# Transformer block with forgetting and stick-breaking attention and gated convolutional feed-forward

A Trainium2 kernel in Tile, and a series of changes to it. Each change is traced through the code, then its result is given.

The kernel normalises 1040 tokens, 16 of them meta tokens, and runs 16 attention heads: eight with a softmax and a forget gate (`b == 0`) and eight with stick-breaking weights (`b == 1`). For each head `weights_of` builds one 128-row block of weights at a time, with TensorE scores in PSUM tile `ps` and VectorE, ScalarE and GpSimd turning them into `pr`; `attention` transposes `pr` and multiplies it by the values. Most matrix products split their fp32 operands into a high and a low F32R part. Gate projections are parked in the DRAM tiles `gd`, attention outputs in `od`; a later phase merges them, normalises, and runs the convolutional feed-forward in groups. Tile derives every semaphore from the reads and writes of the tiles, and pools opened and closed through `ExitStack` reuse the memory.

## The inputs

The reference program's inputs, by name, type and shape:

~~~text
x: float32 [1, 1024, 1024]
meta_tokens: float32 [16, 1024]
norm_gains: float32 [1, 4, 1024]
w_in: float32 [1, 1024, 5128]
b_forget: float32 [1, 8]
w_o_fox: float32 [1, 512, 1024]
w_o_sb: float32 [1, 512, 1024]
w_out: float32 [1, 1024, 1024]
w_up: float32 [1, 1024, 5632]
conv_w: float32 [1, 3, 5632]
conv_b: float32 [1, 5632]
w_down: float32 [1, 2816, 1024]
~~~

## The kernel

This version passes the check below.

~~~python
from contextlib import ExitStack, nullcontext
import numpy as np
import concourse.bass as bass
import concourse.tile as tile
from concourse import mybir
from concourse._compat import with_exitstack
F32 = mybir.dt.float32
F32R = mybir.dt.float32r
BF16 = mybir.dt.bfloat16
AF = mybir.ActivationFunctionType
ALU = mybir.AluOpType
AX = mybir.AxisListType
PSUM = bass.MemoryType.PSUM
DRAM = bass.MemoryType.DRAM
P = 128
D = 1024
KT = 8
NM = 16
NX = 1024
L = NM + NX
A0 = 14
NA = L - A0
NH = 8
DH = 64
DFF = 2816
NK = DFF // P
EPS = 1e-6
BIG = 1e30
GROUPS = [4, 4, 4, 4, 6]
CW = 3 * P + 48
LATE = 8
def cuts(n, most):
    k = -(-n // most)
    w = -(-n // k)
    w += w % 2
    return [(a, min(a + w, n)) for a in range(0, n, w)]
PCS = [(0, 260), (260, 650), (650, L)]
PCA = [(0, 342), (342, 684), (684, NA)]
@with_exitstack
def block_kernel(ctx, tc, xa, xb, wqk, wv, wf, bfg, wg, wo, wout, wup, wdn, gains, conv, cst, out):
    nc = tc.nc
    def f(ap):
        return ap.bitcast(F32)
    cp = ctx.enter_context(tc.tile_pool(name="cst", bufs=1))
    dr = ctx.enter_context(tc.tile_pool(name="dr", bufs=1, space=DRAM))
    wp = ctx.enter_context(tc.tile_pool(name="w", bufs=2))
    pl = ctx.enter_context(tc.tile_pool(name="pl", bufs=2, space=PSUM))
    gn = cp.tile([P, 4, KT], F32, name="gn")
    nc.sync.dma_start(gn, gains)
    eps = cp.tile([P, 1], F32, name="eps")
    nc.vector.memset(eps, EPS)
    one1 = cp.tile([P, 1], F32, name="one1")
    nc.vector.memset(one1, 1.0)
    warm = cp.tile([P, 1], F32, name="warm")
    nc.scalar.activation(warm, one1, AF.Sqrt, bias=eps)
    cs = cp.tile([P, CW], F32, name="cs")
    ident = cs[:, 0:P]
    mean1 = cs[:, 3 * P : 3 * P + 1]
    bmask = cs[:, 3 * P + 8 : 3 * P + 16]
    minim = cs[0:2, 3 * P + 16 : 3 * P + 48]
    cb = cp.tile([P, 2 * NK, 4], F32, name="cb")
    bfs = cp.tile([NH, 1], F32, name="bfs")
    identb = cp.tile([P, P], BF16, name="identb")
    maskb = cp.tile([P, 2, P], BF16, name="maskb")
    def constants():
        nc.sync.dma_start(cs, cst)
        nc.vector.tensor_copy(identb, ident)
        nc.vector.tensor_copy(maskb[:, 0, :], cs[:, P : 2 * P])
        nc.vector.tensor_copy(maskb[:, 1, :], cs[:, 2 * P : 3 * P])
    qsc = cp.tile([P, 2], F32, name="qsc")
    nc.vector.memset(qsc, 1.0)
    nc.vector.memset(qsc[0:DH, 0:1], -0.125)
    nc.vector.memset(qsc[0:DH, 1:2], 0.125)
    one_sq = cp.tile([P, P], F32, name="one_sq")
    nc.vector.memset(one_sq, 1.0)
    def after(ins):
        return tc.issue_after(ins.ins) if ins else nullcontext()
    def sub(eng, dst, a, hi):
        eng.tensor_tensor(dst, a, f(hi), op=ALU.subtract)
    def turn(i):
        return nc.vector if i % 2 else nc.gpsimd
    def load_w(src, n, what, eng=None, into=None, hv=False, behind=(None, None)):
        raw = wp.tile([P, KT * P], F32, tag="wraw", bufs=3, name=f"wr_{what}")
        nc.sync.dma_start(raw[:, :n], src)
        hi, lo = into or (wp.tile([P, KT * P], F32R, tag="whi", name=f"wh_{what}"),
                          wp.tile([P, KT * P], F32R, tag="wlo", name=f"wl_{what}"))
        if hv:
            nc.vector.tensor_copy(hi[:, :n], raw[:, :n])
        else:
            with after(behind[0]):
                nc.scalar.copy(hi[:, :n], raw[:, :n])
        with after(behind[1]):
            sub(eng or nc.gpsimd, lo[:, :n], raw[:, :n], hi[:, :n])
        return hi, lo
    marks = {}
    def products(ps, hi, lo, xs, k0, k1, n0, n1, waits=(None,) * 3):
        xh, xl = xs
        for s, (w, x) in enumerate(((hi, xh), (hi, xl), (lo, xh))):
            with after(waits[s]):
                for k in range(k0, k1):
                    marks["mm"] = nc.tensor.matmul(
                        ps,
                        w[:, k * P : (k + 1) * P],
                        x[:, k - k0, n0:n1],
                        start=(k == k0 and s == 0),
                        stop=(k == k1 - 1 and s == 2),
                    )
    def split_scaled(hi, lo, x, g):
        nc.scalar.activation(hi, x, AF.Copy, scale=g)
        nc.vector.scalar_tensor_tensor(lo, x, g, f(hi), op0=ALU.mult, op1=ALU.subtract)
    def rstd_row(sqs, w, sb, psp, tag, name):
        n = -(-w // P)
        ps = psp.tile([P, 512], F32, tag=tag, name=f"rp_{name}")
        at = [min(P * j, w - P) for j in range(n)]
        for j in range(n):
            for k, sq in enumerate(sqs):
                marks["sum"] = nc.tensor.matmul(ps[:, j : j + 1], sq[:, at[j] : at[j] + P], mean1,
                                                start=(k == 0), stop=(k == len(sqs) - 1))
        rt = sb.tile([P, 4], F32, tag="rstd", bufs=2, name=f"rt_{name}")
        nc.scalar.activation(rt[:, :n], ps[:, :n], AF.Sqrt, bias=eps)
        nc.vector.reciprocal(rt[:, :n], rt[:, :n])
        dg = sb.tile([P, n, P], F32, tag="diag", bufs=1, name=f"dg_{name}")
        nc.vector.tensor_tensor(dg[:, :n, :], ident.unsqueeze(1).to_broadcast([P, n, P]),
                                rt[:, :n].unsqueeze(2).to_broadcast([P, n, P]), op=ALU.mult)
        pr = psp.tile([P, 512], F32, tag=tag, name=f"rr_{name}")
        f0 = w // P
        marks["row"] = nc.tensor.matmul(pr[:, : f0 * P], one_sq, dg[:, :f0, :].rearrange("p a b -> p (a b)"),
                                        start=True, stop=True)
        if f0 < n:
            marks["row"] = nc.tensor.matmul(pr[:, f0 * P : w], one_sq, dg[:, f0, f0 * P - at[f0] :],
                                            start=True, stop=True)
        return pr[:, :w]
    od = [[dr.tile([P, NA], F32, name=f"od{b}{p}") for p in range(4)] for b in range(2)]
    gd = [dr.tile([P, NA], F32, name=f"gd{i}") for i in range(16)]
    hd = [dr.tile([P, KT, n1 - n0], F32, name=f"hd{i}") for i, (n0, n1) in enumerate(PCA)]
    cd = dr.tile([NH, 2, L], F32, name="cd")
    px = ExitStack()
    xp = px.enter_context(tc.tile_pool(name="xp", reuse_waits="tile", bufs=1, side="right"))
    rs1 = xp.tile([P, L], F32, name="rs1")
    with ExitStack() as pa:
        xs = []
        for i, (n0, n1) in enumerate(PCS):
            xs.append((xp.tile([P, KT, n1 - n0], F32R, name=f"xh{i}"),
                       xp.tile([P, KT, n1 - n0], F32R, name=f"xl{i}")))
        pps = pa.enter_context(ExitStack())
        def psum_pools(ns, nt):
            pps.close()
            return [pps.enter_context(tc.tile_pool(name=n, reuse_waits="tile", bufs=k, space=PSUM))
                    for n, k in (("psS", ns), ("psT", nt), ("psO", 1))]
        psS, psT, psO = psum_pools(3, 2)
        ap1 = pa.enter_context(tc.tile_pool(name="ap1", reuse_waits="tile", bufs=1))
        ap2 = pa.enter_context(tc.tile_pool(name="ap2", reuse_waits="tile", bufs=2))
        side = pa.enter_context(ExitStack())
        def side_pool(name, bufs):
            side.close()
            return side.enter_context(tc.tile_pool(name=name, reuse_waits="tile", bufs=bufs, side="right"))
        pn = ExitStack()
        n1p = pn.enter_context(tc.tile_pool(name="n1p", reuse_waits="tile", bufs=2))
        xrs = []
        def x_load(i):
            n0, n1 = PCS[i]
            w = n1 - n0
            xr = n1p.tile([P, KT, w], F32, tag="xr", name=f"xr{i}")
            xrs.append(xr)
            src = xa[:, KT * n0 : KT * n1].rearrange("p (k t) -> p k t", k=KT)
            for k in range(0, KT, 4):
                nc.sync.dma_start(xr[:, k : k + 4, :], src[:, k : k + 4, :])
        def x_split(i):
            for k in range(KT):
                split_scaled(xs[i][0][:, k, :], xs[i][1][:, k, :], xrs[i][:, k, :], gn[:, 0, k : k + 1])
        def x_stats(i):
            n0, n1 = PCS[i]
            w = n1 - n0
            ss = []
            for k in range(0, KT, 4):
                sq = n1p.tile([P, 4, w], F32, tag="sq", bufs=1, name=f"sq{i}{k}")
                xk = xrs[i][:, k : k + 4, :]
                if i == 0:
                    nc.scalar.activation(sq, xk, AF.Square)
                else:
                    nc.gpsimd.tensor_tensor(sq, xk, xk, op=ALU.mult)
                ss.append(n1p.tile([P, w], F32, tag="ss", name=f"ss{i}{k}"))
                nc.vector.tensor_reduce(ss[-1], sq.rearrange("p k t -> p t k"), axis=AX.X, op=ALU.add)
            nc.scalar.copy(rs1[:, n0:n1], rstd_row(ss, w, n1p, psS, "s", f"a{i}"))
        def forget():
            wfr = apl.tile([P, KT, NH], F32, tag="pt", bufs=3, name="wfr")
            nc.sync.dma_start(wfr, wf)
            nc.sync.dma_start(bfs, bfg)
            nc.sync.dma_start(cb, conv)
            wfs = apl.tile([P, KT, 64], F32R, tag="pt", bufs=3, name="wfs")
            nc.vector.memset(f(wfs), 0.0)
            nc.vector.tensor_copy(wfs[:, :, 0:NH], wfr)
            sub(nc.vector, wfs[:, :, 32 : 32 + NH], wfr, wfs[:, :, 0:NH])
            fx = apl.tile([NH, L], F32, tag="pr", bufs=6, name="fx")
            fa = apl.tile([NH, L], F32, tag="pr", bufs=6, name="fa")
            cc = apl.tile([NH, L], F32, tag="pr", bufs=6, name="cc")
            for i, (n0, n1) in enumerate(PCS):
                w = n1 - n0
                pf = psS.tile([64, 512], F32, tag="s", name=f"pf{i}")
                for k in range(KT):
                    for s, x in enumerate(xs[i]):
                        nc.tensor.matmul(pf[:, :w], wfs[:, k, :], x[:, k, :],
                                         start=(k == 0 and s == 0), stop=(k == KT - 1 and s == 1))
                fl = fa[:, n0:n1]
                nc.scalar.copy(fl, pf[32 : 32 + NH, :w])
                nc.vector.tensor_tensor(fx[:, n0:n1], pf[0:NH, :w], fl, op=ALU.add)
                nc.vector.tensor_tensor(fx[:, n0:n1], fx[:, n0:n1], rs1[0:NH, n0:n1], op=ALU.mult)
            nc.vector.tensor_scalar(fx, fx, bfs, None, op0=ALU.add)
            nc.scalar.activation(fa, fx, AF.Abs)
            nc.scalar.activation(fa, fa, AF.Exp, scale=-1.0)
            nc.scalar.activation(fa, fa, AF.Ln, bias=one1[0:NH])
            nc.vector.scalar_tensor_tensor(fa, fx, 0.0, fa, op0=ALU.min, op1=ALU.subtract)
            nc.vector.tensor_tensor_scan(cc, one1[0:NH].to_broadcast([NH, L]), fa, 0.0, op0=ALU.mult, op1=ALU.add)
            for s in range(2):
                ch = apl.tile([NH, L], F32R, tag="pr", bufs=6, name=f"ch{s}")
                if s == 0:
                    nc.scalar.copy(ch, cc)
                    hi = ch
                else:
                    sub(nc.vector, ch, cc, hi)
                nc.sync.dma_start(cd[:, s, :], f(ch))
        ptm = []
        qb = []
        qp = side_pool("qp", 1)
        vms = []
        for i in range(2):
            t = ap1.tile([48, 256], F32R, name=f"ptm{i}")
            nc.vector.memset(f(t), 0.0)
            ptm.append(t)
            t = qp.tile([66, L], F32R, name=f"qb{i}")
            nc.vector.memset(f(t[64:66, :]), 1.0)
            qb.append(t)
            t = ap1.tile([48, 2, 2, DH], F32R, name=f"vm{i}")
            nc.vector.memset(f(t), 0.0)
            vms.append(t)
        smini = [ap1.tile([2, NH, NM], F32, name=f"smini{b}") for b in range(2)]
        vmini = [ap1.tile([P, DH], F32, name=f"vmini{b}") for b in range(2)]
        def v_pair(b, p):
            hi, lo = load_w(wv[b * 4 + p], KT * P, f"v{b}{p}", hv=b or p)
            yield
            vt = ap1.tile([P, L], F32, tag="vt", name=f"vt{b}{p}")
            for i, (n0, n1) in enumerate(PCS):
                if b == 0 and p == 0:
                    ps = psT.tile([P, 512], F32, tag="tr", name=f"pv{b}{p}{i}")
                else:
                    ps = pl.tile([P, 512], F32, tag="lin", name=f"pv{b}{p}{i}")
                products(ps[:, : n1 - n0], hi, lo, xs[i], 0, KT, 0, n1 - n0)
                nc.vector.tensor_tensor(vt[:, n0:n1], ps[:, : n1 - n0], rs1[:, n0:n1], op=ALU.mult)
                yield
            vps, vtag = (psT, "tr") if b else (psS, "s")
            vv = ap2.tile([P, 8, 2, 2, DH], F32R, tag="vv", name=f"vv{b}{p}")
            for g in range(2):
                pt = vps.tile([P, 4, 2, DH], F32, tag=vtag, name=f"vtr{b}{p}{g}")
                for j in range(4):
                    c0 = NM + (4 * g + j) * P
                    nc.tensor.transpose(pt[:, j, :, :].rearrange("p a b -> p (a b)"), vt[:, c0 : c0 + P], ident)
                hv = vv[:, 4 * g : 4 * g + 4, :, 0, :]
                nc.scalar.copy(hv, pt)
                nc.vector.tensor_tensor(vv[:, 4 * g : 4 * g + 4, :, 1, :], pt, f(hv), op=ALU.subtract)
            pt = vps.tile([P, 4, 2, DH], F32, tag=vtag, name=f"vtm{b}{p}")
            nc.tensor.transpose(pt[0:NM, 0, :, :].rearrange("p a b -> p (a b)"), vt[:, 0:NM], ident)
            vm = vms[p % 2]
            src = pt[0:NM, 0, :, :]
            nc.scalar.copy(vm[0:NM, :, 0, :], src)
            nc.scalar.copy(vm[32:48, :, 0, :], src)
            nc.vector.tensor_tensor(vm[0:NM, :, 1, :], src, f(vm[0:NM, :, 0, :]), op=ALU.subtract)
            nc.vector.tensor_tensor(vm[32:48, :, 1, :], src, f(vm[0:NM, :, 0, :]), op=ALU.subtract)
            st = ap2.tile([NM, 2, DH], F32, tag="vst", bufs=1, name=f"vst{b}{p}")
            nc.scalar.copy(st, src)
            for hh in range(2):
                h = 2 * p + hh
                nc.sync.dma_start(vmini[b][NM * h : NM * (h + 1), :], st[:, hh, :])
            yield vv, vm
        def qk_head(b, h):
            hi, lo = load_w(wqk[b * NH + h], KT * P, f"qk{b}{h}", hv=b or h)
            yield
            q2 = ap2.tile([P, L], F32R, tag="q2", name=f"q2{b}{h}")
            k1 = ap2.tile([P, L], F32R, tag="k1", name=f"k1{b}{h}")
            k2 = ap2.tile([66, L], F32R, tag="k2", name=f"k2{b}{h}")
            for i, (n0, n1) in enumerate(PCS):
                ps = pl.tile([P, 512], F32, tag="lin", name=f"pq{b}{h}{i}")
                w = n1 - n0
                products(ps[:, :w], hi, lo, xs[i], 0, KT, 0, w)
                t = ap2.tile([P, 390], F32, tag="qkt", name=f"qkt{b}{h}{i}")[:, :w]
                nc.vector.scalar_tensor_tensor(t, ps[:, :w], qsc[:, b : b + 1], rs1[:, n0:n1],
                                               op0=ALU.mult, op1=ALU.mult)
                nc.scalar.copy(q2[0:DH, n0:n1], t[0:DH])
                sub(nc.gpsimd, q2[DH:P, n0:n1], t[0:DH], q2[0:DH, n0:n1])
                nc.scalar.copy(k1[DH:P, n0:n1], t[DH:P])
                sub(nc.gpsimd, k2[0:DH, n0:n1], t[DH:P], k1[DH:P, n0:n1])
                yield
            nc.sync.dma_start(f(k1[0:DH, :]), f(k1[DH:P, :]))
            if b == 0:
                if h:
                    nc.sync.dma_start(f(k2[64:66, :]), cd[h])
                q1 = qb[h % 2]
                nc.sync.dma_start(f(q1[0:DH, :]), f(q2[0:DH, :]))
                yield q2, k1, q1[0:66, :], k2[0:66, :]
            else:
                yield q2, k1, q2[0:DH, :], k2[0:DH, :]
        def scores(b, ps, q2, k1, q1, k2, t0, tn, s0, s1, diag):
            n = s1 - s0
            nc.tensor.matmul(ps[:tn, :n], q2[:, t0 : t0 + tn], k1[:, s0:s1], start=True, stop=False)
            nc.tensor.matmul(ps[:tn, :n], q1[:, t0 : t0 + tn], k2[:, s0:s1], start=False, stop=not diag)
            if diag:
                nc.tensor.matmul(ps[:, n - P : n], identb, maskb[:, b, :], start=False, stop=True)
        kpp = None
        def weights_of(b, h, qk, i):
            q2, k1, q1, k2 = qk
            w = NM + P * (i + 1)
            t0 = NM + P * i
            pr = apl.tile([P, L], F32, tag="pr", bufs=6, name=f"pr{b}{h}{i}")
            pcs = cuts(w, 512)
            pss = []
            if b == 1:
                kp = kpp.tile([P, L], F32, tag="kp", name=f"kp{h}{i}")
            else:
                mx = apl.tile([P, 8], F32, tag="mx", bufs=4, name=f"mx{h}{i}")
            for k, (s0, s1) in enumerate(pcs):
                n = s1 - s0
                ps = psS.tile([P, 512], F32, tag="s", name=f"s{b}{h}{i}{k}")
                pss.append(ps)
                scores(b, ps, q2, k1, q1, k2, t0, P, s0, s1, s1 == w)
                if i == 0:
                    scores(b, ps[:, 256:272], q2, k1, q1, k2, A0, 2, 0, NM, False)
                    nc.scalar.copy(smini[b][:, h, :], ps[0:2, 256:272])
                if b == 0:
                    nc.vector.tensor_reduce(mx[:, k : k + 1], ps[:, :n], axis=AX.X, op=ALU.min)
                else:
                    nc.scalar.activation(kp[:, s0:s1], ps[:, :n], AF.Sigmoid, scale=-1.0)
                    nc.scalar.activation(pr[:, s0:s1], ps[:, :n], AF.Sigmoid)
            if b == 0:
                m = mx[:, 0:1]
                if len(pcs) > 1:
                    m = mx[:, 3:4]
                    nc.vector.tensor_reduce(m, mx[:, 0 : len(pcs)], axis=AX.X, op=ALU.min)
                for k, (s0, s1) in enumerate(pcs):
                    nc.scalar.activation(pr[:, s0:s1], pss[k][:, : s1 - s0], AF.Exp, bias=m, scale=-1.0,
                                         accum_out=mx[:, 4 + k : 5 + k])
                z = mx[:, 4:5]
                if len(pcs) > 1:
                    z = mx[:, 7:8]
                    nc.vector.tensor_reduce(z, mx[:, 4 : 4 + len(pcs)], axis=AX.X, op=ALU.add)
                nc.vector.reciprocal(z, z)
                nc.gpsimd.tensor_scalar(pr[:, :w], pr[:, :w], z, None, op0=ALU.mult)
            else:
                r = kp[:, 0:w][:, ::-1]
                nc.vector.tensor_tensor_scan(r, r, r, 1.0, op0=ALU.mult, op1=ALU.bypass)
                nc.gpsimd.tensor_tensor(pr[:, : w - 1], pr[:, : w - 1], kp[:, 1:w], op=ALU.mult)
            return pr
        def attention(b, h, qk, vv, vm):
            p, hh = h // 2, h % 2
            for c in range(4):
                prs = [weights_of(b, h, qk, 2 * c + tb) for tb in range(2)]
                po = psO.tile([P, 256], F32, tag="o", name=f"po{b}{h}{c}")
                tm = psT.tile([P, 512], F32, tag="tr", name=f"tm{b}{h}{c}")
                for tb in range(2):
                    nc.tensor.transpose(tm[0:NM, tb * P : (tb + 1) * P], prs[tb][:, 0:NM], ident)
                pm = ptm[c % 2]
                nc.scalar.copy(pm[0:NM, :], tm[0:NM, 0:256])
                nc.vector.tensor_tensor(pm[32:48, :], tm[0:NM, 0:256], f(pm[0:NM, :]), op=ALU.subtract)
                nc.tensor.matmul(po, vm[:, hh, :, :].rearrange("p a b -> p (a b)"), pm, start=True, stop=False)
                for g in range(c + 1):
                    last = g == c
                    tl = [(2 * g, 0), (2 * g, 1)] + ([] if last else [(2 * g + 1, 0)]) + [(2 * g + 1, 1)]
                    tr = psT.tile([P, 512], F32, tag="tr", name=f"tr{b}{h}{c}{g}")
                    for x, (j, tb) in enumerate(tl):
                        nc.tensor.transpose(tr[:, x * P : (x + 1) * P],
                                            prs[tb][:, NM + j * P : NM + (j + 1) * P], ident)
                    n = P * len(tl)
                    pt = apl.tile([P, 2, 512], F32R, tag="pt", bufs=3, name=f"pt{b}{h}{c}{g}")
                    nc.scalar.copy(pt[:, 0, :n], tr[:, :n])
                    nc.vector.tensor_tensor(pt[:, 1, :n], tr[:, :n], f(pt[:, 0, :n]), op=ALU.subtract)
                    for j in range(2):
                        vj = vv[:, 2 * g + j, hh, :, :].rearrange("p a b -> p (a b)")
                        for s in range(2):
                            o0 = P if (last and j == 1) else 0
                            nc.tensor.matmul(po[:, o0:256], vj, pt[:, s, 256 * j : min(256 * j + 256, n)],
                                             start=False, stop=(last and j == 1 and s == 1))
                ot = apl.tile([DH, 256], F32, tag="ot", name=f"ot{b}{h}{c}")
                nc.scalar.copy(ot, po[DH:P, :])
                os_ = apl.tile([DH, 256], F32, tag="os", name=f"os{b}{h}{c}")
                nc.vector.tensor_tensor(os_, po[0:DH, :], ot, op=ALU.add)
                nc.sync.dma_start(od[b][p][hh * DH : (hh + 1) * DH, 2 + 256 * c : 258 + 256 * c], os_)
                if c == 0 and h == NH - 1:
                    mini(b)
        def mini(b):
            s = smini[b]
            w = ap1.tile([2, NH, NM], F32, name=f"mw{b}")
            nc.vector.tensor_tensor(
                s, s, minim[:, b * NM : (b + 1) * NM].unsqueeze(1).to_broadcast([2, NH, NM]), op=ALU.add)
            if b == 0:
                m = ap1.tile([2, NH], F32, name="mm")
                nc.vector.tensor_reduce(m, s, axis=AX.X, op=ALU.min)
                nc.vector.tensor_tensor(s, s, m.unsqueeze(2).to_broadcast([2, NH, NM]), op=ALU.subtract)
                nc.scalar.activation(w, s, AF.Exp, scale=-1.0)
                nc.vector.tensor_reduce(m, w, axis=AX.X, op=ALU.add)
                nc.vector.reciprocal(m, m)
                nc.vector.tensor_tensor(w, w, m.unsqueeze(2).to_broadcast([2, NH, NM]), op=ALU.mult)
            else:
                nc.scalar.activation(w, s, AF.Sigmoid)
                nc.scalar.activation(s, s, AF.Sigmoid, scale=-1.0)
                for h in range(NH):
                    r = s[:, h, :][:, ::-1]
                    nc.vector.tensor_tensor_scan(r, r, r, 1.0, op0=ALU.mult, op1=ALU.bypass)
                nc.vector.tensor_tensor(w[:, :, 0 : NM - 1], w[:, :, 0 : NM - 1], s[:, :, 1:NM], op=ALU.mult)
            tp = psT.tile([P, 512], F32, tag="tr", name=f"mt{b}")
            nc.tensor.transpose(tp[:, 0:2], w.rearrange("p a b -> p (a b)"), ident[0:2, 0:2])
            e = ap1.tile([P, 2], F32, name=f"me{b}")
            nc.scalar.copy(e, tp[:, 0:2])
            x = ap1.tile([P, NH, 2], F32, name=f"mx{b}")
            nc.vector.tensor_tensor(x, e.unsqueeze(1).to_broadcast([P, NH, 2]),
                                    bmask.unsqueeze(2).to_broadcast([P, NH, 2]), op=ALU.mult)
            po = psT.tile([P, 512], F32, tag="tr", name=f"mo{b}")
            nc.tensor.matmul(po[0:DH, 0:16], vmini[b], x.rearrange("p a b -> p (a b)"), start=True, stop=True)
            o = ap1.tile([DH, NH, 2], F32, name=f"mos{b}")
            nc.scalar.copy(o, po[0:DH, 0:16].rearrange("p (a b) -> p a b", a=NH))
            for h in range(NH):
                nc.sync.dma_start(od[b][h // 2][(h % 2) * DH : (h % 2 + 1) * DH, 0:2], o[:, h, :])
        def gate(x):
            i = x // 2 + 8 * (x % 2)
            hi, lo = load_w(wg[i], KT * P, f"g{i}")
            for k, (n0, n1) in enumerate(PCS):
                m0 = max(n0, A0)
                w = n1 - m0
                ps = pl.tile([P, 512], F32, tag="lin", name=f"pg{i}{k}")
                products(ps[:, :w], hi, lo, xs[k], 0, KT, m0 - n0, n1 - n0)
                st = xp.tile([P, 390], F32, tag="gst", bufs=2, name=f"gst{i}{k}")
                nc.vector.tensor_tensor(st[:, :w], ps[:, :w], rs1[:, m0:n1], op=ALU.mult)
                nc.sync.dma_start(gd[i][:, m0 - A0 : n1 - A0], st[:, :w])
        heads = [(b, h) for b in range(2) for h in range(NH)]
        def prep(x):
            b, h = heads[x]
            if h % 2 == 0:
                prep.v = list(v_pair(b, h // 2))[-1]
            return list(qk_head(b, h))[-1], prep.v
        x_load(0)
        x_split(0)
        gv, gq = v_pair(0, 0), qk_head(0, 0)
        next(gv)
        constants()
        next(gq)
        x_load(1)
        for i in range(len(PCS)):
            if i:
                x_split(i)
            x_stats(i)
            if i == 0:
                x_load(2)
            next(gv)
            next(gq)
        pn.close()
        apl = pa.enter_context(tc.tile_pool(name="apl", reuse_waits="tile", bufs=2))
        prep.v = next(gv)
        nxt = next(gq), prep.v
        forget()
        nc.sync.dma_start(f(nxt[0][3][64:66, :]), cd[0])
        for x, (b, h) in enumerate(heads):
            qk, (vv, vm) = nxt
            attention(b, h, qk, vv, vm)
            if x + 1 == NH:
                psS, psT, psO = psum_pools(2, 3)
                kpp = side_pool("kpp", 2)
            if x + 1 < len(heads):
                nxt = prep(x + 1)
            if x < len(heads) - LATE:
                gate(x)
    with ExitStack() as pc:
        x2p = pc.enter_context(tc.tile_pool(name="x2p", reuse_waits="tile", bufs=1))
        def x2_tile(i, t, dt, name):
            return x2p.tile([P, KT, PCA[i][1] - PCA[i][0]], dt, tag=f"x{t}{i}", name=f"{name}{i}")
        rs2 = x2p.tile([P, NA], F32, name="rs2")
        psE = pc.enter_context(tc.tile_pool(name="psE", reuse_waits="tile", bufs=1, space=PSUM))
        with ExitStack() as pb:
            with ExitStack() as pb1:
                ga = pb1.enter_context(tc.tile_pool(name="ga", reuse_waits="tile", bufs=2))
                psB = pb1.enter_context(tc.tile_pool(name="psB", reuse_waits="tile", bufs=2, space=PSUM))
                os2 = []
                for i, (n0, n1) in enumerate(PCA):
                    oh, ol = x2_tile(i, "h", F32R, "oh"), x2_tile(i, "l", F32R, "ol")
                    os2.append((oh, ol))
                    for kt in range(KT):
                        raw = ga.tile([P, n1 - n0], F32, tag="oraw", bufs=6, name=f"oraw{i}{kt}")
                        nc.sync.dma_start(raw, od[kt // 4][kt % 4][:, n0:n1])
                        nc.scalar.copy(oh[:, kt, :], raw)
                        nc.vector.tensor_tensor(ol[:, kt, :], raw, f(oh[:, kt, :]), op=ALU.subtract)
                for x in range(len(heads) - LATE, len(heads)):
                    gate(x)
                px.close()
                pm = ExitStack()
                mp = pm.enter_context(tc.tile_pool(name="mp", reuse_waits="tile", bufs=1, side="right"))
                mh = [mp.tile([P, KT, n1 - n0], F32R, name=f"mh{i}") for i, (n0, n1) in enumerate(PCA)]
                ml = [mp.tile([P, KT, n1 - n0], F32R, name=f"ml{i}") for i, (n0, n1) in enumerate(PCA)]
                for o in range(KT):
                    hi, lo = load_w(wo[o], KT * P, f"o{o}")
                    gs = []
                    for b in range(2):
                        g = ga.tile([P, NA], F32, tag=f"g{b}", name=f"gs{o}{b}")
                        nc.sync.dma_start(g, gd[b * 8 + o])
                        nc.scalar.activation(g, g, AF.Sigmoid)
                        gs.append(g)
                    for i, (n0, n1) in enumerate(PCA):
                        w = n1 - n0
                        for b in range(2):
                            ps = psB.tile([P, 512], F32, tag=f"y{b}", name=f"y{o}{i}{b}")
                            oh, ol = os2[i]
                            products(ps[:, :w], hi, lo,
                                     (oh[:, 4 * b : 4 * b + 4, :], ol[:, 4 * b : 4 * b + 4, :]),
                                     4 * b, 4 * b + 4, 0, w)
                            nc.vector.tensor_tensor(gs[b][:, n0:n1], ps[:, :w], gs[b][:, n0:n1], op=ALU.mult)
                        m = gs[0][:, n0:n1]
                        nc.vector.tensor_tensor(m, m, gs[1][:, n0:n1], op=ALU.add)
                        nc.scalar.copy(mh[i][:, o, :], m)
                        nc.gpsimd.tensor_tensor(ml[i][:, o, :], m, f(mh[i][:, o, :]), op=ALU.subtract)
            hp = pb.enter_context(tc.tile_pool(name="hp", reuse_waits="tile", bufs=1))
            psN = pb.enter_context(tc.tile_pool(name="psN", reuse_waits="tile", bufs=4, space=PSUM))
            x2 = [None] * len(PCA)
            WMX = max(n1 - n0 for n0, n1 in PCA)
            def row(tag, i, bufs=2):
                w = PCA[i][1] - PCA[i][0]
                return hp.tile([P, WMX], F32, tag=tag, bufs=bufs, name=f"{tag}{i}")[:, :w]
            mixed = {}
            def merge(i, o):
                n0, n1 = PCA[i]
                w = n1 - n0
                if o == 0:
                    mixed[i] = x2_tile(i, "l", F32, "mixed"), row("sa", i)
                mg, sa = mixed[i]
                hi, lo = load_w(wout[o], KT * P, f"wo{i}{o}", nc.gpsimd if o in (2, 5) or (i and o == 7) else nc.vector)
                ps = pl.tile([P, 512], F32, tag="lin", name=f"pm{i}{o}")
                products(ps[:, :w], hi, lo, (mh[i], ml[i]), 0, KT, 0, w)
                nc.scalar.activation(mg[:, o, :], ps[:, :w], AF.Copy, scale=gn[:, 1, o : o + 1])
                if o == 0:
                    nc.scalar.activation(sa, ps[:, :w], AF.Square)
                else:
                    s2 = row("s2", i)
                    marks["s2"] = nc.scalar.activation(s2, ps[:, :w], AF.Square)
                    marks["sa"] = nc.vector.tensor_tensor(sa, sa, s2, op=ALU.add)
            def norms(i):
                n0, n1 = PCA[i]
                w = n1 - n0
                end = i == len(PCA) - 1
                mg, sa = mixed[i]
                xr = hp.tile([P, KT, WMX], F32, tag="xr", bufs=2, name=f"xr2{i}")[:, :, :w]
                nc.sync.dma_start(xr, xb[:, KT * n0 : KT * n1].rearrange("p (k t) -> p k t", k=KT))
                rs = rstd_row([sa], w, hp, psN, "ms", f"b{i}").unsqueeze(1)
                yield
                step = 2 if end else 4
                for k in range(0, KT, step):
                    mk, xk = mg[:, k : k + step, :], xr[:, k : k + step, :]
                    with after(k and end and last):
                        nc.vector.tensor_tensor(mk, mk, rs.to_broadcast([P, step, w]), op=ALU.mult)
                    last = (nc.vector if k < KT - step else nc.gpsimd).tensor_tensor(xk, mk, xk, op=ALU.add)
                nc.sync.dma_start(hd[i], xr)
                x2[i] = (x2_tile(i, "h", F32R, "x2h"), x2_tile(i, "l", F32R, "x2l"))
                for k in range(KT):
                    split_scaled(x2[i][0][:, k, :], x2[i][1][:, k, :], xr[:, k, :], gn[:, 2, k : k + 1])
                sqs = []
                for k in range(0, KT, 4):
                    sq = hp.tile([P, 4, WMX], F32, tag="sq", bufs=1, name=f"sq2{i}{k}")[:, :, :w]
                    xk = xr[:, k : k + 4, :]
                    if end or (i and k):
                        nc.scalar.activation(sq, xk, AF.Square)
                    else:
                        nc.gpsimd.tensor_tensor(sq, xk, xk, op=ALU.mult)
                    ss = row("ss", i)
                    nc.vector.tensor_reduce(ss, sq.rearrange("p k t -> p t k"), axis=AX.X, op=ALU.add)
                    sqs.append(ss)
                yield
                nc.scalar.copy(rs2[:, n0:n1], rstd_row(sqs, w, hp, psN, "ms", f"c{i}"))
                yield
            for i in range(len(PCA)):
                for o in range(KT):
                    merge(i, o)
                    if i and o == 1:
                        norm = norms(i - 1)
                        for _ in range(3 if i < len(PCA) - 1 else 2):
                            next(norm)
            pm.close()
            up = pc.enter_context(tc.tile_pool(name="up", reuse_waits="tile", bufs=2, side="right"))
            def up_products(x, wt, u, pieces, waits=(None,) * 3):
                for i in pieces:
                    n0, n1 = PCA[i]
                    ps, tag = (psE, "end") if i == len(PCA) - 1 else (pl, "lin")
                    ps = ps.tile([P, 512], F32, tag=tag, name=f"pu{x}{i}")[:, : n1 - n0]
                    products(ps, *wt, x2[i], 0, KT, 0, n1 - n0, waits)
                    nc.vector.tensor_tensor(u[:, n0:n1], ps, rs2[:, n0:n1], op=ALU.mult)
            def up_start(x, behind=(None, None)):
                wt = load_w(wup[x], KT * P, f"u{x}", nc.vector if x < 4 else nc.gpsimd, behind=behind)
                return wt, up.tile([P, NA], F32, tag="u", name=f"u{x}")
            tail = norms(len(PCA) - 1)
            done, last = marks["mm"], (marks["s2"], marks["sa"])
            next(tail)
            sm, rw = marks["sum"], marks["row"]
            next(norm)
            waits = [(done,) * 3, (sm, sm, rw), (rw,) * 3, (rw,) * 3]
            early = {}
            for x in range(2):
                early[x] = up_start(x, last if x else (None, None))
                for i in range(len(PCA) - 1):
                    up_products(x, *early[x], [i], waits.pop(0))
            next(tail)
            next(tail)
        accp = pc.enter_context(tc.tile_pool(name="accp", reuse_waits="tile", bufs=1))
        psM = pc.enter_context(tc.tile_pool(name="psM", reuse_waits="tile", bufs=2, space=PSUM))
        psD = pc.enter_context(tc.tile_pool(name="psD", reuse_waits="tile", bufs=3, space=PSUM))
        acc = accp.tile([P, KT, NX], F32, name="acc")
        NB = NX // 2
        def up_tile(k):
            cv = []
            parts = [(0, NX)] if k < NK - 1 else [(c, c + 256) for c in range(0, NX, 256)]
            gh = up.tile([P, NX], F32R, tag="gh", bufs=6, name=f"gh{k}")
            gl = up.tile([P, NX], F32R, tag="gl", bufs=6, name=f"gl{k}")
            for s in range(2):
                x = 2 * k + s
                wt, u = early[x] if x in early else up_start(x)
                up_products(x, wt, u, range(len(PCA) - 1 if x in early else 0, len(PCA)))
                c = (up if s == 0 else accp).tile([P, NX], F32, tag=f"c{s}", bufs=2 - s, name=f"c{x}")
                cv.append(c)
                for c0, c1 in parts:
                    cc = c[:, c0:c1]
                    nc.scalar.activation(cc, u[:, c0 + 2 : c1 + 2], AF.Identity, bias=cb[:, x, 3:4], scale=cb[:, x, 2:3])
                    for tap in (1, 0):
                        nc.vector.scalar_tensor_tensor(cc, u[:, c0 + tap : c1 + tap], cb[:, x, tap : tap + 1], cc,
                                                       op0=ALU.mult, op1=ALU.add)
                    if s == 0:
                        nc.scalar.activation(cc, cc, AF.Gelu_apprx_tanh)
                    else:
                        nc.vector.tensor_tensor(cc, cv[0][:, c0:c1], cc, op=ALU.mult)
                        nc.scalar.copy(gh[:, c0:c1], cc)
                        sub(nc.vector if len(parts) > 1 else nc.gpsimd, gl[:, c0:c1], cc, gh[:, c0:c1])
            return gh, gl
        def down_block(gs, hi, lo, c0, c1, name):
            ps = psD.tile([P, NB], F32, tag="dn", name=f"pd{name}")[:, : c1 - c0]
            for k, (gh, gl) in enumerate(gs):
                for s, (w, x) in enumerate(((hi, gh), (hi, gl), (lo, gh))):
                    nc.tensor.matmul(ps, w[:, k * P : (k + 1) * P], x[:, c0:c1],
                                     start=(k == 0 and s == 0), stop=(k == len(gs) - 1 and s == 2))
            return ps
        def down(gi, k0, gs):
            n = len(gs)
            for o in range(KT):
                hi, lo = load_w(wdn[o][:, k0 * P : (k0 + n) * P], n * P, f"d{gi}{o}")
                for t in range(2):
                    ps = down_block(gs, hi, lo, t * NB, (t + 1) * NB, f"{gi}{o}{t}")
                    a = acc[:, o, t * NB : (t + 1) * NB]
                    if gi == 0:
                        nc.scalar.copy(a, ps)
                    else:
                        nc.vector.tensor_tensor(a, ps, a, op=ALU.add)
        pend = None
        k0 = 0
        for gi, n in enumerate(GROUPS):
            gs = []
            for k in range(n):
                gs.append(up_tile(k0 + k))
                if k == 0 and pend is not None:
                    down(*pend)
            pend = (gi, k0, gs)
            k0 += n
        gi, k0, gs = pend
        n = len(gs)
        wl = []
        for o in range(KT):
            if o % 3 == 0:
                hi4 = x2p.tile([P, 3, n * P], F32R, tag=f"xh{o // 3}", name=f"wlh{o}")
                lo4 = x2p.tile([P, 3, n * P], F32R, tag=f"xl{o // 3}", name=f"wll{o}")
            wl.append(load_w(wdn[o][:, k0 * P : (k0 + n) * P], n * P, f"dl{o}", turn(o),
                             (hi4[:, o % 3, :], lo4[:, o % 3, :])))
        TW = 256
        NT = NX // TW
        sas = {}
        def last_down(t, o):
            c0, c1 = t * TW, (t + 1) * TW
            if o == 0:
                sas[t] = up.tile([P, TW], F32, tag="c0", bufs=2, name=f"fsa{t}")
            ps = down_block(gs, *wl[o], c0, c1, f"{gi}{o}{t}")
            a = acc[:, o, c0:c1]
            nc.vector.tensor_tensor(a, ps, a, op=ALU.add)
            if o == 0:
                nc.scalar.activation(sas[t], a, AF.Square)
            else:
                s2 = up.tile([P, TW], F32, tag="u", name=f"fs{t}{o}")
                nc.scalar.activation(s2, a, AF.Square)
                nc.vector.tensor_tensor(sas[t], sas[t], s2, op=ALU.add)
            nc.scalar.activation(a, a, AF.Copy, scale=gn[:, 3, o : o + 1])
        def last_norm(t):
            c0, c1 = t * TW, (t + 1) * TW
            hrs = []
            for o in range(0, KT, 4):
                hr = wp.tile([P, 4, TW], F32, tag="wraw", bufs=3, name=f"hr{t}{o}")
                hrs.append(hr)
                for i, (n0, n1) in enumerate(PCA):
                    x0, x1 = max(n0, c0 + 2), min(n1, c1 + 2)
                    if x0 < x1:
                        nc.sync.dma_start(hr[:, :, x0 - 2 - c0 : x1 - 2 - c0], hd[i][:, o : o + 4, x0 - n0 : x1 - n0])
            rs = rstd_row([sas[t]], TW, up, psM, "ms", f"d{t}")
            rs = rs.unsqueeze(1).to_broadcast([P, 2, TW])
            for o in range(0, KT, 2):
                a = acc[:, o : o + 2, c0:c1]
                nc.vector.tensor_tensor(a, a, rs, op=ALU.mult)
                (nc.gpsimd if o < 4 else nc.vector).tensor_tensor(a, a, hrs[o // 4][:, o % 4 : o % 4 + 2, :], op=ALU.add)
                (nc.sync if o % 4 else nc.scalar).dma_start(out[o : o + 2, :, c0:c1].rearrange("k p t -> p k t"), a)
        for t in range(NT):
            for o in range(KT):
                last_down(t, o)
                if t and o == 1:
                    last_norm(t - 1)
        last_norm(NT - 1)
def _blocks(w):
    k, n = w.shape
    return np.ascontiguousarray(
        w.reshape(k // P, P, n // P, P).transpose(2, 1, 0, 3)).reshape(n // P, P, k)
def _layout(x, meta_tokens, norm_gains, w_in, b_forget, w_o_fox, w_o_sb, w_out, w_up, conv_w, conv_b, w_down):
    wi = w_in[0]
    cols = np.split(wi, np.cumsum([512, 512, 512, 8, 512, 512, 512, 1024, 1024])[:-1], axis=1)
    qa, ka, va, fa, qb, kb, vb, ga, gb = cols
    def qk(q, k):
        return np.concatenate([q.reshape(D, NH, 1, DH), k.reshape(D, NH, 1, DH)], axis=2).reshape(D, 2 * NH * DH)
    r = {}
    xt = np.concatenate([meta_tokens, x[0]], axis=0).T.reshape(KT, P, L).transpose(1, 0, 2)
    r["xa"] = np.concatenate([xt[:, :, a:b].reshape(P, -1) for a, b in PCS], axis=1)
    r["xb"] = np.concatenate([xt[:, :, A0 + a : A0 + b].reshape(P, -1) for a, b in PCA], axis=1)
    r["wqk"] = _blocks(np.concatenate([qk(qa, ka), qk(qb, kb)], axis=1))
    r["wv"] = _blocks(np.concatenate([va, vb], axis=1))
    r["wf"] = fa.reshape(KT, P, NH).transpose(1, 0, 2)
    r["bfg"] = b_forget[0].reshape(NH, 1)
    r["wg"] = _blocks(np.concatenate([ga, gb], axis=1))
    r["wo"] = _blocks(np.concatenate([w_o_fox[0], w_o_sb[0]], axis=0))
    r["wout"] = _blocks(w_out[0])
    r["wup"] = _blocks(w_up[0].reshape(D, 2, NK, P).transpose(0, 2, 1, 3).reshape(D, 2 * DFF))
    r["wdn"] = _blocks(w_down[0])
    r["gains"] = norm_gains[0].reshape(4, KT, P).transpose(2, 0, 1)
    cvw = np.concatenate([conv_w[0], conv_b], axis=0)
    r["conv"] = cvw.reshape(4, 2, NK, P).transpose(3, 2, 1, 0).reshape(P, 2 * NK, 4)
    cst = np.zeros((P, CW), np.float32)
    t = np.arange(P)[:, None]
    s = np.arange(P)[None, :]
    cst[:, 0:P] = t == s
    cst[:, P : 2 * P] = np.where(s > t, BIG, 0.0)
    cst[:, 2 * P : 3 * P] = np.where(s >= t, -BIG, 0.0)
    c = 3 * P
    cst[:, c : c + 1] = 1.0 / D
    cst[:, c + 8 : c + 16] = (t // NM) == np.arange(8)[None, :]
    tm = np.arange(A0, NM)[:, None]
    sm = np.arange(NM)[None, :]
    cst[0:2, c + 16 : c + 32] = np.where(sm > tm, BIG, 0.0)
    cst[0:2, c + 32 : c + 48] = np.where(sm >= tm, -BIG, 0.0)
    r["cst"] = cst
    return r
_INS = ["xa", "xb", "wqk", "wv", "wf", "bfg", "wg", "wo", "wout", "wup", "wdn", "gains", "conv", "cst"]
def kernel(**inputs):
    import concourse.bacc as _bacc
    from concourse.bass_utils import run_bass_kernel_spmd as _run
    laid = _layout(**{k: np.asarray(v) for k, v in inputs.items()})
    nc = _bacc.Bacc("TRN2", target_bir_lowering=False, num_devices=1)
    arrays, args = {}, []
    for name in _INS:
        a = np.ascontiguousarray(laid[name])
        arrays[f"in_{name}"] = a
        args.append(nc.dram_tensor(f"in_{name}", a.shape, mybir.dt.from_np(a.dtype), kind="ExternalInput").ap())
    args.append(nc.dram_tensor("out_0", (KT, P, NX), F32, kind="ExternalOutput").ap())
    with tile.TileContext(nc, schedule_with_timeline_sim=True) as tc:
        block_kernel(tc, *args)
    r = _run(nc, [arrays], core_ids=[0])
    o = r.results[0]["out_0"]
    return np.ascontiguousarray(o.reshape(D, NX).T).reshape(1, NX, D)
~~~

## The check

Each version is built for the chip and then run in the instruction-level simulator with its race detector on. The run must end, and the outputs must be finite and agree with the reference within bounds. A version can fail by a data race (a PSUM bank conflict among them), a semaphore race, a deadlock, NaN or inf, wrong values, a read of memory that it has not written, or a refusal by the build. The simulator fills memory that was never written with NaN and refuses most reads of bytes that still belong to an earlier tile. Tile gives a tile its slot at its first write; tiles of one tag take their slots in the order in which the code first writes them, while other ready work may be reordered; a deadlock over slots is found when the kernel is built.

## Change 1, to the kernel above

~~~diff
--- before.py
+++ after.py
@@ -6,7 +6,6 @@
 from concourse._compat import with_exitstack
 F32 = mybir.dt.float32
 F32R = mybir.dt.float32r
-BF16 = mybir.dt.bfloat16
 AF = mybir.ActivationFunctionType
 ALU = mybir.AluOpType
 AX = mybir.AxisListType
@@ -28,7 +27,7 @@
 BIG = 1e30
 GROUPS = [4, 4, 4, 4, 6]
 CW = 3 * P + 48
-LATE = 8
+LATE = 7
 def cuts(n, most):
     k = -(-n // most)
     w = -(-n // k)
@@ -60,13 +59,8 @@
     minim = cs[0:2, 3 * P + 16 : 3 * P + 48]
     cb = cp.tile([P, 2 * NK, 4], F32, name="cb")
     bfs = cp.tile([NH, 1], F32, name="bfs")
-    identb = cp.tile([P, P], BF16, name="identb")
-    maskb = cp.tile([P, 2, P], BF16, name="maskb")
     def constants():
         nc.sync.dma_start(cs, cst)
-        nc.vector.tensor_copy(identb, ident)
-        nc.vector.tensor_copy(maskb[:, 0, :], cs[:, P : 2 * P])
-        nc.vector.tensor_copy(maskb[:, 1, :], cs[:, 2 * P : 3 * P])
     qsc = cp.tile([P, 2], F32, name="qsc")
     nc.vector.memset(qsc, 1.0)
     nc.vector.memset(qsc[0:DH, 0:1], -0.125)
@@ -301,9 +295,10 @@
         def scores(b, ps, q2, k1, q1, k2, t0, tn, s0, s1, diag):
             n = s1 - s0
             nc.tensor.matmul(ps[:tn, :n], q2[:, t0 : t0 + tn], k1[:, s0:s1], start=True, stop=False)
-            nc.tensor.matmul(ps[:tn, :n], q1[:, t0 : t0 + tn], k2[:, s0:s1], start=False, stop=not diag)
+            nc.tensor.matmul(ps[:tn, :n], q1[:, t0 : t0 + tn], k2[:, s0:s1], start=False, stop=True)
             if diag:
-                nc.tensor.matmul(ps[:, n - P : n], identb, maskb[:, b, :], start=False, stop=True)
+                d = ps[:, n - P : n]
+                nc.vector.tensor_tensor(d, d, cs[:, P : 2 * P], op=ALU.add)
         kpp = None
         def weights_of(b, h, qk, i):
             q2, k1, q1, k2 = qk
@@ -320,7 +315,7 @@
                 n = s1 - s0
                 ps = psS.tile([P, 512], F32, tag="s", name=f"s{b}{h}{i}{k}")
                 pss.append(ps)
-                scores(b, ps, q2, k1, q1, k2, t0, P, s0, s1, s1 == w)
+                scores(b, ps, q2, k1, q1, k2, t0, P, s0, s1, b == 0 and s1 == w)
                 if i == 0:
                     scores(b, ps[:, 256:272], q2, k1, q1, k2, A0, 2, 0, NM, False)
                     nc.scalar.copy(smini[b][:, h, :], ps[0:2, 256:272])
@@ -344,8 +339,12 @@
                 nc.vector.reciprocal(z, z)
                 nc.gpsimd.tensor_scalar(pr[:, :w], pr[:, :w], z, None, op0=ALU.mult)
             else:
-                r = kp[:, 0:w][:, ::-1]
-                nc.vector.tensor_tensor_scan(r, r, r, 1.0, op0=ALU.mult, op1=ALU.bypass)
+                r = kp[:, w - P : w][:, ::-1]
+                nc.vector.tensor_tensor_scan(r, r, cs[:, 2 * P : 3 * P][:, ::-1], 1.0, op0=ALU.mult, op1=ALU.max)
+                r = kp[:, 0 : w - P][:, ::-1]
+                nc.vector.tensor_tensor_scan(r, r, r, kp[:, w - P : w - P + 1], op0=ALU.mult, op1=ALU.bypass)
+                d = pr[:, w - P : w]
+                nc.vector.scalar_tensor_tensor(d, cs[:, 2 * P : 3 * P], 0.5, d, op0=ALU.is_lt, op1=ALU.mult)
                 nc.gpsimd.tensor_tensor(pr[:, : w - 1], pr[:, : w - 1], kp[:, 1:w], op=ALU.mult)
             return pr
         def attention(b, h, qk, vv, vm):
@@ -738,7 +737,7 @@
     s = np.arange(P)[None, :]
     cst[:, 0:P] = t == s
     cst[:, P : 2 * P] = np.where(s > t, BIG, 0.0)
-    cst[:, 2 * P : 3 * P] = np.where(s >= t, -BIG, 0.0)
+    cst[:, 2 * P : 3 * P] = s >= t
     c = 3 * P
     cst[:, c : c + 1] = 1.0 / D
     cst[:, c + 8 : c + 16] = (t // NM) == np.arange(8)[None, :]
~~~

The change replaces the `identb`/`maskb` matmul with a VectorE add of the mask for `b == 0` and 0/1 masking in the scans and `pr` for `b == 1`, and sets `LATE` to 7. Two things are to be checked: whether the add into `d` lands between the score matmuls and every read of `ps`, and whether the two chained scans leave `kp` equal to the unmasked suffix products.

In `scores` the second matmul now ends its group with `stop=True`, and `nc.vector.tensor_tensor(d, d, cs[:, P : 2 * P], op=ALU.add)` follows, with `d` as its one PSUM input. The last piece is 144 to 456 columns wide, so the 128 mask columns fit in it. `tensor_reduce` and the `AF.Exp` activation read the same `ps` later in the code, so Tile orders them behind the add. At `i == 0` a `start=True` matmul into columns 256:272 follows; the Trainium skill's page "PSUM — Partial Sum Buffer" says this clears status bits, not data, so columns 0:144 keep their mask.

For `b == 1` the first scan steps leftward with state = max(state × `kp`, mask). Where `s >= t` that is max(`kp`, 1) = 1; elsewhere it is the running product. The second scan continues it from `kp[:, w - P : w - P + 1]`. The `is_lt` product zeroes `pr` where the mask is 1, column `w - 1` included.

`LATE = 7` gives `gate` x = 0 to 8 in the head loop and 9 to 15 afterwards, each once.

Verdict: it passes the check.

Result: the version passed the check.

## Change 2, to the kernel above

~~~diff
--- before.py
+++ after.py
@@ -738,7 +738,7 @@
     s = np.arange(P)[None, :]
     cst[:, 0:P] = t == s
     cst[:, P : 2 * P] = np.where(s > t, BIG, 0.0)
-    cst[:, 2 * P : 3 * P] = np.where(s >= t, -BIG, 0.0)
+    cst[:, 2 * P : 3 * P] = s >= t
     c = 3 * P
     cst[:, c : c + 1] = 1.0 / D
     cst[:, c + 8 : c + 16] = (t // NM) == np.arange(8)[None, :]
~~~

The change makes the third block of `cst` hold 1 where `s >= t` and 0 elsewhere, in place of `-BIG` and 0. Two things are to be checked: whether `maskb[:, 1, :]`, added to the scores through `identb`, drives `pr` to 0 and `kp` to 1 at masked columns, and whether `minim`, which `mini` reads, keeps its own mask values.

`constants` copies `cs[:, 2 * P : 3 * P]` into `maskb[:, 1, :]`, which now holds 1 where `s >= t`. The `identb` matmul therefore adds 1 to the score of each disallowed key. At a raw score of 0, `pr` becomes sigmoid(1) = 0.731 and `kp` becomes sigmoid(-1) = 0.269, where stick-breaking needs 0 and 1. No later line of `weights_of` masks the `b == 1` branch.

Take row 0 of a block with raw scores of 0. All 128 diagonal columns are disallowed for it. The reversed scan multiplies 0.269 by itself 128 times, about 1e-73, which fp32 holds as 0, so every allowed older key gets weight 0. Column `w - 1` of `pr` is outside the product `pr[:, : w - 1]` and keeps 0.731 for a key that lies ahead of the row.

`minim` is `cs[0:2, 3 * P + 16 : 3 * P + 48]`, filled by two other lines with `BIG` and `-BIG`, so `mini` stays right for its two rows. The remaining columns of `od[1]` are finite and wrong, and they flow into the output.

Verdict: it gives wrong values.

Result: the version gave wrong values.

~~~text
output 0 (1, 1024, 1024): relative error 9.762e-01 (under 2e-2 is asked for); farthest at (0, 841, 89): -3.329853057861328 for 4.657819747924805
~~~

## Change 3, on top of change 1

~~~diff
--- before.py
+++ after.py
@@ -315,7 +315,7 @@
                 n = s1 - s0
                 ps = psS.tile([P, 512], F32, tag="s", name=f"s{b}{h}{i}{k}")
                 pss.append(ps)
-                scores(b, ps, q2, k1, q1, k2, t0, P, s0, s1, b == 0 and s1 == w)
+                scores(b, ps, q2, k1, q1, k2, t0, P, s0, s1, s1 == w)
                 if i == 0:
                     scores(b, ps[:, 256:272], q2, k1, q1, k2, A0, 2, 0, NM, False)
                     nc.scalar.copy(smini[b][:, h, :], ps[0:2, 256:272])
~~~

The change makes `weights_of` request the diagonal mask add in `scores` for `b == 1` as well as `b == 0`. Two things are to be checked: whether both Sigmoid activations give finite values where `BIG` from `cs[:, P : 2 * P]` was added, and whether the `ALU.max` scan and the `is_lt` product fix `kp` and `pr` at those columns whatever the scores there.

`scores` now adds `cs[:, P : 2 * P]` for `b == 1` too, before both Sigmoid activations read `ps`; Tile orders them by that tile. A score plus 1e30 is 1e30, a finite fp32 number. The Trainium skill's page "ScalarE activation tables: per-element evaluation and per-set limits" says an input beyond a function's threshold takes its saturation cubic, and the kernel above already gives Sigmoid inputs of about 1e30 and -1e30. So where `s > t`, `kp` is 0 and `pr` is 1, both finite.

The first scan starts at state 1 and computes max(state × `kp`, mask) from the right. Where `s > t` the mask is 1 and the step is max(0, 1) = 1. At `s == t` nothing was added, `kp` is at most 1, and the step again gives 1. Where `s < t` the mask is 0 and the state is multiplied by an untouched `kp`.

The `is_lt` test yields 0 wherever the mask is 1, so the 1s in `pr` become 1 × 0 = 0. The zeros in `kp` were overwritten by the in-place scan. Every weight with `s < t` comes from scores to which 0 was added.

Verdict: it passes the check.

Result: the version passed the check.

## Change 4, to the kernel above

~~~diff
--- before.py
+++ after.py
@@ -344,8 +344,12 @@
                 nc.vector.reciprocal(z, z)
                 nc.gpsimd.tensor_scalar(pr[:, :w], pr[:, :w], z, None, op0=ALU.mult)
             else:
-                r = kp[:, 0:w][:, ::-1]
-                nc.vector.tensor_tensor_scan(r, r, r, 1.0, op0=ALU.mult, op1=ALU.bypass)
+                r = kp[:, w - P : w][:, ::-1]
+                nc.vector.tensor_tensor_scan(r, r, cs[:, 2 * P : 3 * P][:, ::-1], 1.0, op0=ALU.mult, op1=ALU.max)
+                r = kp[:, 0 : w - P][:, ::-1]
+                nc.vector.tensor_tensor_scan(r, r, r, kp[:, w - P : w - P + 1], op0=ALU.mult, op1=ALU.bypass)
+                d = pr[:, w - P : w]
+                nc.vector.scalar_tensor_tensor(d, cs[:, 2 * P : 3 * P], 0.5, d, op0=ALU.is_lt, op1=ALU.mult)
                 nc.gpsimd.tensor_tensor(pr[:, : w - 1], pr[:, : w - 1], kp[:, 1:w], op=ALU.mult)
             return pr
         def attention(b, h, qk, vv, vm):
@@ -738,7 +742,7 @@
     s = np.arange(P)[None, :]
     cst[:, 0:P] = t == s
     cst[:, P : 2 * P] = np.where(s > t, BIG, 0.0)
-    cst[:, 2 * P : 3 * P] = np.where(s >= t, -BIG, 0.0)
+    cst[:, 2 * P : 3 * P] = s >= t
     c = 3 * P
     cst[:, c : c + 1] = 1.0 / D
     cst[:, c + 8 : c + 16] = (t // NM) == np.arange(8)[None, :]
~~~

The change turns the third block of `cst` into a 0/1 mask and applies it to `kp` and `pr` with two scans and an `is_lt` product, keeping the `maskb` matmul. Two things are to be checked: whether columns to which `maskb[:, 1, :]` adds 1 leave no trace in the final `kp` and `pr`, and whether the second scan starts from the first scan's finished value at `w - P`.

`maskb[:, 1, :]` holds 1 where `s >= t`, so the `identb` matmul raises those scores by 1 and leaves columns with `s < t` alone. Both Sigmoids give values between 0 and 1 there. The first scan computes max(state × `kp`, mask) from the right, starting at 1: at raised columns max(`kp`, 1) = 1, written over the raised `kp`. The mask is 0 further left, and max(state × `kp`, 0) is the plain product. In `pr`, `cs[:, 2 * P : 3 * P]` `is_lt` 0.5 is false at the raised columns, which become 0. No trace of the added 1 remains.

Column `w - P` is the last one that the reversed first scan writes. The second scan takes `kp[:, w - P : w - P + 1]` as its starting scalar. The Trainium skill's page "VectorE: DVE Perf Modes" warns that such a scalar is read stale without a semaphore, even on one engine; Tile records the overlap inside `kp` and supplies the wait. The product therefore continues into columns 0 to `w - P - 1`, and row 0 of each block enters with 1.

Verdict: it passes the check.

Result: the version passed the check.

## Change 5, on top of change 4

~~~diff
--- before.py
+++ after.py
@@ -742,7 +742,7 @@
     s = np.arange(P)[None, :]
     cst[:, 0:P] = t == s
     cst[:, P : 2 * P] = np.where(s > t, BIG, 0.0)
-    cst[:, 2 * P : 3 * P] = s >= t
+    cst[:, 2 * P : 3 * P] = np.where(s >= t, -BIG, 0.0)
     c = 3 * P
     cst[:, c : c + 1] = 1.0 / D
     cst[:, c + 8 : c + 16] = (t // NM) == np.arange(8)[None, :]
~~~

The change restores `-BIG` in place of 1 where `s >= t` in the third block of `cst`, leaving the scans and the `is_lt` product as they are. Two things are to be checked: whether `pr` is 0 at every masked column after the `is_lt` product, and whether the `ALU.max` scan over the restored block holds `kp` at 1 through the masked columns.

`cs[:, 2 * P : 3 * P]` holds -1e30 where `s >= t` and 0 elsewhere. Both are below 0.5, so the `is_lt` comparison is true in every column and the product multiplies `pr` by 1. The same block reaches `maskb[:, 1, :]`, and the `identb` matmul adds about -1e30 to every disallowed score before the activations. `AF.Sigmoid` of that is 0, so `pr` is already 0 at each masked column, `w - 1` among them, and stays 0.

The other activation takes `scale=-1.0`, so it sees about +1e30 at those columns and writes `kp` = 1. The first scan begins at state 1 and computes max(state × `kp`, block). At masked columns that is max(1 × 1, -1e30) = 1: the factor holds the state, and the maximum selects it. At columns with `s < t` the block is 0, the product is never negative, and max returns the product. The second scan carries on from column `w - P`. `kp` is therefore the product over allowed keys alone, and `pr[:, : w - 1]` times `kp[:, 1:w]` gives the stick-breaking weights.

Verdict: it passes the check.

Result: the version passed the check.
